# A change to a kernel

A Trainium2 kernel in raw Bass. Each change is traced through the code before it is run; then its result is given, and at the end why.

## The inputs

From the reference program:

~~~python
D_MODEL = 2048
BATCH = 1
SEQ = 512
DEPTH = 1
DEC_BATCH = 8
DEC_SEQ = 4
PAST_LEN = 4096
PAGE_SIZE = 128
MIX_A = D_MODEL // 2
MIX_B = D_MODEL - MIX_A
GDN_HEADS = 8
GDN_DK = MIX_A // GDN_HEADS
GDN_DV = MIX_A // GDN_HEADS
QK_W = GDN_HEADS * GDN_DK
QKV_W = 2 * QK_W + GDN_HEADS * GDN_DV
CONV_W = 4
CHUNK = 64
POOL_WINDOWS = (2, 4, 8, 16)
POOL_GROUPS = len(POOL_WINDOWS)
POOL_CH = MIX_B // POOL_GROUPS
POOL_BUF = max(POOL_WINDOWS) - 1
N_MEM = 256
X_HEADS = 4
X_HEAD_DIM = D_MODEL // X_HEADS
EPS = 1e-6
COL_ZA = QKV_W
COL_A = COL_ZA + GDN_HEADS * GDN_DV
COL_B = COL_A + GDN_HEADS
COL_U = COL_B + GDN_HEADS
COL_ZB = COL_U + MIX_B
IN_COLS = COL_ZB + MIX_B
kernel_name = "hymba_gdn_pool_memxattn_step"
_drawn_inputs = setup_inputs
def setup_inputs(seed: int = 0) -> dict:
    key = jax.random.key(seed)
    ks = jax.random.split(key, 26)
    f32 = jnp.float32
    n_l = DEPTH
    def nrm(k, shape, scale):
        return jax.random.normal(k, shape, f32) * scale
    def gain(k, shape):
        return 1.0 + 0.02 * jax.random.normal(k, shape, f32)
    dt = jnp.exp(jax.random.uniform(ks[11], (n_l, GDN_HEADS), f32, math.log(1e-3), math.log(1e-1)))
    dt_bias = dt + jnp.log(-jnp.expm1(-dt))
    a_log = jnp.log(jax.random.uniform(ks[12], (n_l, GDN_HEADS), f32, 1.0, 16.0))
    return {
        "x_prompt": nrm(ks[0], (BATCH, SEQ, D_MODEL), 1.0),
        "x_sample": nrm(ks[1], (DEC_BATCH, DEC_SEQ, D_MODEL), 1.0),
        "mem_prompt": nrm(ks[2], (BATCH, N_MEM, D_MODEL), 1.0),
        "cache_mem_k": nrm(ks[3], (n_l, DEC_BATCH, N_MEM, X_HEADS, X_HEAD_DIM), 1.0),
        "cache_mem_v": nrm(ks[4], (n_l, DEC_BATCH, N_MEM, X_HEADS, X_HEAD_DIM), 1.0),
        "state_delta": nrm(ks[5], (n_l, DEC_BATCH, GDN_HEADS, GDN_DK, GDN_DV), 0.1),
        "state_conv": nrm(ks[6], (n_l, DEC_BATCH, CONV_W - 1, QKV_W), 1.0),
        "state_pool": nrm(ks[7], (n_l, DEC_BATCH, POOL_BUF, MIX_B), 1.0),
        "norm_mix": gain(ks[8], (n_l, D_MODEL)),
        "w_in": nrm(ks[9], (n_l, D_MODEL, IN_COLS), D_MODEL ** -0.5),
        "conv_w": nrm(ks[10], (n_l, CONV_W, QKV_W), CONV_W ** -0.5),
        "a_log": a_log,
        "dt_bias": dt_bias,
        "gdn_norm": gain(ks[13], (n_l, GDN_DV)),
        "pool_w": nrm(ks[14], (n_l, POOL_GROUPS, POOL_CH, POOL_CH), POOL_CH ** -0.5),
        "pool_scale": gain(ks[15], (n_l, MIX_B)),
        "w_out": nrm(ks[16], (n_l, D_MODEL, D_MODEL), D_MODEL ** -0.5),
        "norm_mem": gain(ks[17], (n_l, D_MODEL)),
        "norm_cross": gain(ks[18], (n_l, D_MODEL)),
        "w_cq": nrm(ks[19], (n_l, D_MODEL, D_MODEL), D_MODEL ** -0.5),
        "w_ck": nrm(ks[20], (n_l, D_MODEL, D_MODEL), D_MODEL ** -0.5),
        "w_cv": nrm(ks[21], (n_l, D_MODEL, D_MODEL), D_MODEL ** -0.5),
        "w_co": nrm(ks[22], (n_l, D_MODEL, D_MODEL), D_MODEL ** -0.5),
        "norm_final": gain(ks[23], (D_MODEL,)),
    }
def setup_inputs(seed=0):
    import zlib
    import numpy as np
    out = dict(_drawn_inputs(seed))
    spreads = {}
    factors = {'gdn_norm': 7.543,
     'pool_scale': 8.0,
     'norm_mem': 2.824,
     'norm_cross': 8.0,
     'norm_final': 2.868}
    for name, (base, spread) in spreads.items():
        noise = np.random.default_rng([zlib.crc32(name.encode()), seed]).standard_normal(out[name].shape)
        drawn = base * np.exp(spread * noise) if base else spread * noise
        out[name] = jnp.asarray(drawn.astype(out[name].dtype))
    for name, factor in factors.items():
        out[name] = (out[name] * factor).astype(out[name].dtype)
    return out
~~~

## The kernel

This version passes the check below. Parts that the changes do not touch are left out, as marked.

~~~python
from contextlib import ExitStack
import numpy as np
import concourse.bass as bass
from concourse import mybir
F32 = mybir.dt.float32
F32R = mybir.dt.float32r
ALU = mybir.AluOpType
ACT = mybir.ActivationFunctionType
AX_X = mybir.AxisListType.X
P = 128
D = 2048
KT = D // P
# ... lines 13 to 15 left out
TOK = SEQ + NS
HALF = TOK // 2
HEADS = 8
# ... lines 19 to 60 left out
def constants():
# ... lines 62 to 76 left out
    for g, w in enumerate(WINDOWS):
        c[:, C_INV + 16 * g:C_INV + 16 * g + 16] = 1.0 / np.minimum(w, np.arange(16) + 1)
    c[:, C_EPS] = EPS
    c[:, C_LNQ] = -0.5 * np.log(P)
    c[:, C_REQ:] = (np.arange(NS)[None, :] // NT == np.arange(NB)[:, None]).reshape(1, NB * NS)
    return c
class Reused:
    def __init__(self, sem, left_at):
        self.sem, self.left_at = sem, left_at
    def at(self, v):
        return v + self.left_at
class Tiles:
    def __init__(self, wait, run):
        self.wait, self.run = wait, run
def build(nc, t):
    with ExitStack() as ctx:
        ARENA, ARENA_END = 16512, 229344
        def sem(name):
            return ctx.enter_context(nc.semaphore(name))
        def put(name, shape, dtype, at):
            return nc.alloc_sbuf_tensor_at(name, [P] + list(shape), dtype, offset=ARENA + 4 * at)
        def area(start, end):
            pos = [start]
            def take(name, shape, dtype=F32):
                n = int(np.prod(shape))
                o = put(name, shape, dtype, pos[0])
                pos[0] += -(-n // 8) * 8
                assert pos[0] <= end, (name, pos[0], end)
                return o
            take.pos = pos
            return take
        M_RAW = 0
        M_HIGH = M_RAW + 4 * D
        M_A = M_HIGH + 2 * D
        M_B = M_A + 2 * KT * TOK
        M_C = M_B + KT * TOK
        M_END = (ARENA_END - ARENA) // 32 * 8
        raw = [put(f"w_raw{i}", [KT, P], F32, M_RAW + i * D) for i in range(4)]
        low = [put(f"w_low{i}", [KT, P], F32R, M_RAW + i * D) for i in range(4)]
        high = [put(f"w_high{i}", [KT, P], F32R, M_HIGH + i * D) for i in range(2)]
        raw_wide = [put(f"w_raw_wide{i}", [KW, 512], F32, M_RAW + i * D) for i in range(4)]
        low_wide = [put(f"w_low_wide{i}", [KW, 512], F32R, M_RAW + i * D) for i in range(4)]
        high_wide = [put(f"w_high_wide{i}", [KW, 512], F32R, M_HIGH + i * D) for i in range(2)]
        a_hi = put("a_hi", [KT, TOK], F32R, M_A)
        a_lo = put("a_lo", [KT, TOK], F32R, M_A + KT * TOK)
        keep = area(M_C, M_END)
        cst = keep("cst", [NCONST])
        gain = keep("gain", [NGAIN])
        convw = keep("convw", [4, 3, HEADS])
        cols = keep("cols", [4, 5, HEADS])
        stat = keep("stat", [16])
        M_W = keep.pos[0]
        M_HIMIX = M_END - KT * TOK
        M_DELTA = M_W + 3400
        M_ROWS = M_END - 576
        ident = cst[:, C_ID:C_ID + P]
        ones = cst[:, C_ONE:C_ONE + P]
        eps_col = cst[:, C_EPS:C_EPS + 1]
        pj = ctx.enter_context(nc.psum_tensor("pj", [P, 4, 512], F32))
        dk = ctx.enter_context(nc.psum_tensor("dk", [P, 4, 512], F32))
        xT_d = nc.dram_tensor("xT_scratch", [KT, P, TOK], F32, kind="Internal").ap()
        x2T_d = nc.dram_tensor("x2T_scratch", [KT, P, TOK], F32, kind="Internal").ap()
        kT_d = nc.dram_tensor("kT_scratch", [KT, P, MEM], F32, kind="Internal").ap()
        row_d = nc.dram_tensor("row_scratch", [2, HEADS, TOK], F32, kind="Internal").ap()
        def at_least(eng, s, v):
            if not (isinstance(v, int) and v <= 0):
                if isinstance(s, Reused):
                    eng.wait_ge(s.sem, s.at(v))
                else:
                    eng.wait_ge(s, v)
        w_loaded = [sem(f"w_loaded{i}") for i in range(4)]
# ... lines 148 to 153 stand in the diff
        COUNT = {"mem": 8, "head": 8, "pool": 4, "out": 4, "cq": 4, "co": 4}
        w_in, w_out, w_cq, w_ck, w_cv, w_co = (t[n].rearrange("o (k p) n -> p (o k) n", p=P)
                                               for n in ("w_in", "w_out", "w_cq", "w_ck", "w_cv", "w_co"))
        def source(stage, j, q, v=False):
            if stage == "mem":
                return (w_cv if v else w_ck)[:, KW * q:KW * q + KW, bass.ds((j - 4 if v else j) * 512, 512)]
            if stage == "head":
                return w_in[:, :, bass.ds(j * P + q * MIX, P)]
            if stage == "pool":
                return w_in[:, :, bass.ds(j * 256 + (COL_ZB if q < 2 else COL_U) + (q % 2) * P, P)]
            return {"out": w_out, "cq": w_cq, "co": w_co}[stage][:, :, bass.ds(j * 512 + q * P, P)]
        def load_ahead(sp, stage, j, q, v=False):
            n = FIRST[stage] + j
            if q == 0:
                src = source(stage, j, 3, v)
            elif isinstance(j, int) and j + 1 == COUNT[stage]:
                if stage == "co":
                    return
                src = source(STAGES[STAGES.index(stage) + 1], 0, q - 1)
            else:
                src = source(stage, j + 1, q - 1, v or (isinstance(j, int) and j == 3))
            at_least(sp, tile_done, 4 * n + q)
            wide = stage == "mem" and not (j + 1 == COUNT[stage] and q > 0)
            dst = (raw_wide if wide else raw)[(q + 3) % 4]
            sp.dma_start(dst[:], src).then_inc(w_loaded[(q + 3) % 4], 16)
        def is_mem(n):
            return isinstance(n, int) and n < FIRST["head"]
        def cast_high(act, stage, j, q):
            n = FIRST[stage] + j + q // 4
            q = q % 4
# ... lines 184 to 190 stand in the diff
            n = FIRST[stage] + j + q // 4
            q = q % 4
            if isinstance(n, int) and 4 * n >= NTILE:
                return
# ... lines 195 to 219 stand in the diff
            return pj[:, 2 * (q % 2):2 * (q % 2) + 2, 0:HALF] if n_tok == TOK else pj[:, 2 * (q % 2), 0:n_tok]
        def halves(x):
            return x.rearrange("p (b n) -> p b n", b=2)
        hm_hi = put("hm_hi", [KT, MEM], F32R, M_B)
        hm_lo = put("hm_lo", [KT, MEM], F32R, M_B + KT * MEM)
        vrow = put("vrow", [2, P], F32, M_A)
        scrow = put("scrow", [QKV], F32, M_W)
        sct = put("sct", [3, HEADS, NB, 3], F32, M_END - 3 * HEADS * NB * 3)
        take = area(M_W, M_END - 576)
        xin = [take(f"xin{i}", [D]) for i in range(2)]
        xst = take("xst", [D])
        xsm = put("xsm", [D], F32, M_A + KT * TOK)
        xts = take("xts", [KT, P])
        kts = take("kts", [4, MEM])
        mst = take("mst", [2, 512])
        const_loaded, vec_loaded, vec_turned, vec_ready = (sem(n) for n in (
            "const_loaded", "vec_loaded", "vec_turned", "vec_ready"))
        x_loaded, squared, rooted, inverted, x_scaled = (sem(n) for n in (
            "x_loaded", "squared", "rooted", "inverted", "x_scaled"))
        x_turned = sem("x_turned")
        x_high = sem("x_high")
        x_bank = sem("x_bank")
        xts_stored, kts_stored, m_turned, kts_ready, mst_stored = (sem(n) for n in (
            "xts_stored", "kts_stored", "m_turned", "kts_ready", "mst_stored"))
        mem1_loaded = sem("mem1_loaded")
        MEM_GROUPS, KEY_GROUPS = 8, 4
        def banks_before(n):
            return 0 if n == 0 else 8 * (n - 1)
        def x_stats(act, n, src, rows):
            if n == 1:
                act.wait_ge(mem1_loaded, 16)
            else:
                act.wait_ge(x_loaded, 16 * max(n, 1))
            xs, o = (xsm, 4) if n == 1 else (xst, 0)
            if n != 1:
                at_least(act, x_turned, banks_before(n))
            act.activation(xs[0:rows, :], src[0:rows, :], ACT.Square,
                           accum_out=stat[0:rows, o:o + 1]).then_inc(squared, 1)
            act.wait_ge(squared, n + 1)
            if n == 0:
                act.wait_ge(const_loaded, 16)
            act.activation(stat[0:rows, o + 1:o + 2], stat[0:rows, o:o + 1], ACT.Sqrt, scale=1.0 / D,
                           bias=eps_col[0:rows, :]).then_inc(rooted, 1)
        def x_scale(dve, n, src, rows):
            xs, o = (xsm, 4) if isinstance(n, int) and n == 1 else (xst, 0)
            dve.wait_ge(rooted, n + 1)
            dve.reciprocal(stat[0:rows, o + 2:o + 3], stat[0:rows, o + 1:o + 2]).then_inc(inverted, 1)
            dve.wait_ge(inverted, n + 1)
            dve.tensor_scalar(xs[0:rows, :], src[0:rows, :], stat[0:rows, o + 2:o + 3], None, ALU.mult).then_inc(x_scaled, 1)
        def x_turn(pe, src, c, slot, part, rows):
            at_least(pe, x_bank, c - 1)
            for m in range(4):
                k = 4 * part + m
                mm = pe.transpose(dk[:, slot % 3, m * rows:(m + 1) * rows], src[0:rows, k * P:(k + 1) * P],
                                  ident[0:rows, 0:rows])
            mm.then_inc(x_turned, 1)
        def x_take_high(act, c, slot, part, dst, lo, rows, g0):
            act.wait_ge(x_turned, c + 1)
            for m in range(4):
                k = 4 * part + m
                a = act.activation(dst[:, k, bass.ds(lo, rows)], dk[:, slot % 3, m * rows:(m + 1) * rows], ACT.Copy,
                                   scale=gain[:, g0 + k:g0 + k + 1])
            a.then_inc(x_high, 1)
        def x_take_low(dve, nhigh, slot, part, hi, dst, lo, rows, g0):
            dve.wait_ge(x_high, nhigh + 1)
            for m in range(4):
                k = 4 * part + m
                a = dve.scalar_tensor_tensor(dst[:, k, bass.ds(lo, rows)], dk[:, slot % 3, m * rows:(m + 1) * rows],
# ... lines 288 to 334 left out
        def multiply_mem(pe, j, q, steps):
            w = 4 * j + q
            pe.wait_ge(hi_cast, w + 1)
# ... lines 338 to 340 left out
            for wt, xs in ((high_wide[q % 2], (hm_hi, hm_lo)), (low_wide[q], (hm_hi,))):
                if len(xs) == 1:
                    pe.wait_ge(lo_split, w + 1)
                for k in range(KW):
                    for x in xs:
                        for m in range(2):
                            mm = pe.matmul(pj[:, 2 * (j % 2) + m, :], x[:, KW * q + k, m * P:(m + 1) * P], wt[:, k, :],
                                           start=(q == 0 and u == 0), stop=(q == 3 and u == 11))
                        if u == 11:
                            mm.then_inc(tile_done, 1)
                        for step in steps.get(u, ()):
                            step(pe)
                        u += 1
        def pe_mem(pe):
# ... lines 355 to 391 left out
            for j in range(MEM_GROUPS):
                for q in range(4):
                    steps = {}
                    if j == 0:
                        pe.wait_ge(x_bank, 2 * q + 2)
                        if q < 3:
                            steps = {2: [turn_mem(2 * q + 2)], 7: [turn_mem(2 * q + 3)]}
                    if 1 <= j <= 5:
                        steps = {3: [turn(j, 2 * q)], 9: [turn(j, 2 * q + 1)]}
                    if 1 <= j <= KEY_GROUPS and 1 <= q <= 2:
                        steps[6] = [turn_keys(j - 1, q - 1)]
                    if j == 7 and q == 0:
                        steps[6] = [turn_conv]
                    multiply_mem(pe, j, q, steps)
        def take_natural(eng, g, m):
            eng.wait_ge(tile_done, 4 * g + 4)
# ... lines 408 to 410 left out
            o, i = mst[:, m, :], pj[:, 2 * (g % 2) + m, :]
# ... lines 412 to 523 left out
        mixo = put("mixo", [KT, TOK], F32, M_B)
# ... lines 525 to 565 left out
        ab_raw = take("ab_raw", [KT, 16])
        ab_f = take("ab_f", [KT, 64])
        ab_hi = take("ab_hi", [KT, 64], F32R)
        ab_lo = take("ab_lo", [KT, 64], F32R)
# ... lines 570 to 598 left out
        def pe_rows(pe):
            pe.wait_ge(ab_low, 1)
            pe.wait_ge(vec_ready, 2)
            for k in range(KT):
                for m, (wt, x) in enumerate(((ab_hi, a_hi), (ab_hi, a_lo), (ab_lo, a_hi))):
                    for b in range(2):
                        mm = pe.matmul(dk[0:64, b, 0:HALF], wt[:, k, :], x[:, k, b * HALF:(b + 1) * HALF],
                                       start=(k == 0 and m == 0), stop=(k == KT - 1 and m == 2))
# ... lines 607 to 681 left out
        def pe_cols(pe):
            pe.wait_ge(row_ready, 1)
            for i, r in enumerate((r_g, r_beta, r_egl, r_nb)):
# ... lines 685 to 692 left out
        def pool_ext(pool, h, q):
            if isinstance(h, int) and h == 0 and q == 0:
# ... lines 695 to 705 left out
        def act_take(act, h, q):
            act.wait_ge(tile_done, 4 * (8 + h) + q + 1)
# ... lines 708 to 713 left out
            act.activation(ext[:, 3:3 + HALF], pj[:, b, 0:HALF], ACT.Copy)
            act.activation(ext[:, 3 + HALF:3 + SEQ], pj[:, b + 1, 0:SEQ - HALF], ACT.Copy)
            act.activation(ext_sample(ext)[:, :, 3:CSEG],
                           pj[:, b + 1, SEQ - HALF:HALF].rearrange("p (b t) -> p b t", b=NB), ACT.Copy).then_inc(pj_read, 1)
        def pe_ext(h, q):
            def step(pe):
                pe.wait_ge(ecol_ready, 3 * h + q + 1)
                pe.transpose(pj[0:3, 2 * (q % 2), 0:P], ext[:, SEQ:SEQ + 3], ident)
                pe.transpose(pj[0:24, 2 * (q % 2), P:2 * P], ecol[:].rearrange("p b j -> p (b j)"), ident).then_inc(ext_turned, 1)
            return step
        def act_st(act, h, q):
            act.wait_ge(ext_turned, 3 * h + q + 1)
            at_least(act, st_stored, 96 * h)
            act.activation(st[0:3, q, 0, :], pj[0:3, 2 * (q % 2), 0:P], ACT.Copy)
            act.activation(st[0:24, q, 1, :], pj[0:24, 2 * (q % 2), P:2 * P], ACT.Copy).then_inc(st_ready, 1)
# ... lines 729 to 980 left out
        def pe_delta(n):
# ... lines 982 to 1121 left out
            return [norms, gram, replicate, turn_v, Tiles(level16_p_wait, level16_p), Tiles(level16_u_wait, level16_u), Tiles(level32_p_wait, level32_p), Tiles(level32_u_wait, level32_u), Tiles(level64_p_wait, level64_p), Tiles(level64_u_wait, level64_u),
# ... lines 1123 to 1131 left out
        def delta_steps(n):
            steps = [{}, {}, {}, {}]
            for (q, k), f in zip(PLACE, pe_delta(n)):
                steps[q].setdefault(k, []).append(f)
            return steps
        def sp_delta(sp, n, q):
            if q == 0:
# ... lines 1139 to 1141 left out
                for i, o in enumerate((gcb, betab)):
# ... lines 1143 to 1157 left out
        def is_first(h):
            return isinstance(h, int) and h == 0
        def sp_heads(sp):
            def body(h):
                for q in range(4):
                    load_ahead(sp, "head", h, q)
# ... lines 1164 to 1176 left out
        def act_heads(act):
            def body(h):
                for q in range(4):
                    def cast():
                        cast_high(act, "head", h, q + 1)
# ... lines 1182 to 1200 left out
        def dve_heads(dve):
            def body(h):
                for q in range(4):
                    def split():
                        split_low(dve, "head", h, q + 1)
# ... lines 1206 to 1242 left out
        def pe_heads(pe):
            def body(h):
                steps = delta_steps(h - 1) if not is_first(h) else [{5: [pe_rows]}, {}, {}, {4: [pe_cols]}]
                for q in range(4):
                    if q > 0:
                        steps[q].setdefault(EXT_AT[q], []).append(pe_ext(h, q - 1))
                    at_least(pe, st_ready, (3 * h, 0, 3 * h + 1, 3 * h + 2)[q])
                    multiply(pe, "head", h, q, tokens(a_hi), tokens(a_lo), TOK, steps[q])
# ... lines 1251 to 1262 left out
        mix_hi = put("mix_hi", [KT, TOK], F32R, M_HIMIX)
        mix_lo = put("mix_lo", [KT, TOK], F32R, M_B)
# ... lines 1265 to 1302 left out
        def act_pool(act):
            def body(g):
                first = is_first(g)
                for q in range(4):
# ... lines 1307 to 1327 left out
                    act.wait_ge(tile_done, w + 1)
# ... lines 1329 to 1335 left out
                    act.activation(ux[:, BUF:BUF + HALF], pj[:, b, 0:HALF], ACT.Copy)
                    act.activation(ux[:, BUF + HALF:BUF + SEQ], pj[:, b + 1, 0:SEQ - HALF], ACT.Copy)
                    act.activation(u_sample(ux)[:, :, BUF:USEG],
                                   pj[:, b + 1, SEQ - HALF:HALF].rearrange("p (b t) -> p b t", b=NB), ACT.Copy)
                    act.activation(u_sample(ux)[:, :, 0:BUF],
                                   pj[:, b, HALF:HALF + NB * BUF].rearrange("p (b j) -> p b j", b=NB), ACT.Copy).then_inc(pj_read, 1)
            for g in range(NG):
                body(g)
        def act_ust(act, g, i):
            act.wait_ge(ux_turned, 2 * g + i + 1)
            at_least(act, ust_stored, 16 * 9 * (2 * g + i))
            act.activation(ust[0:BUF, 0, :], pj[0:BUF, 2 * i, 0:P], ACT.Copy)
            act.activation(ust[0:NS, 1, :], pj[0:NS, 2 * i, P:2 * P], ACT.Copy).then_inc(ust_ready, 1)
        MIX_PARTS = ((0, 4), (4, 8), (8, 14), (14, 16))
        def mix_take_high(act, m):
# ... lines 1351 to 1357 left out
            act.activation(mix_hi[:, a:b, :], mixo[:, a:b, :], ACT.Copy).then_inc(mix_high, 1)
        def mix_take_low(dve, m):
            a, b = MIX_PARTS[m]
            dve.wait_ge(mix_high, m + 1)
            dve.tensor_tensor(mix_lo[:, a:b, :], mixo[:, a:b, :], mix_hi[:, a:b, :].bitcast(F32), ALU.subtract).then_inc(mix_low, 1)
# ... lines 1363 to 1425 left out
        def pe_ux(g, i):
            def step(pe):
                pe.wait_ge(ucol_ready, 2 * g + i + 1)
                pe.transpose(pj[0:BUF, 2 * i, 0:P], ux[:, SEQ:SEQ + BUF], ident)
                pe.transpose(pj[0:NS, 2 * i, P:2 * P], ucol[:], ident).then_inc(ux_turned, 1)
# ... lines 1431 to 1444 left out
        def pe_pool(pe):
            def body(g):
                first = is_first(g)
                steps = delta_steps(HEADS - 1) if first else [{}, {}, {}, {}]
                if not first:
                    steps[0][9] = [pe_ux(g - 1, 1)]
                    steps[1][4] = [pe_map(g - 1)]
                steps[3].setdefault(2, []).append(pe_ux(g, 0))
                for q in range(4):
# ... lines 1454 to 1458 left out
                    if q >= 2:
                        pe.wait_ge(spool_loaded, 16 * g + 16)
                        pe.wait_ge(pj_read, w - 1)
                        pe.transpose(pj[:, 2 * (q % 2), HALF:HALF + NB * BUF], spool[0:NB * BUF, (q - 2) * P:(q - 1) * P],
                                     ident[0:NB * BUF, 0:NB * BUF]).then_inc(spool_turned, 1)
                    multiply(pe, "pool", g, q, tokens(a_hi), tokens(a_lo), TOK, steps[q])
# ... lines 1465 to 1474 left out
        (h_high, h_low, sqx_ready, acc_zero, acc_done) = (sem(n) for n in (
            "h_high", "h_low", "sqx_ready", "acc_zero", "acc_done"))
        def sp_residual(sp, stage, j, q):
            src = xT_d if stage == "out" else x2T_d
            r = (0 if stage == "out" else 16) + 4 * j + q
            if not (isinstance(r, int) and r < 2):
                sp.wait_ge(pj_read, 4 * FIRST[stage] + 4 * j + q - 1)
# ... lines 1482 to 1499 left out
            body(1)
            body(2)
            body(3)
        def sp_x2(sp, j, q):
            sp.dma_start(x2T_d[4 * j + q, :, :], x2[q % 2][:]).then_inc(x2_stored[q % 2], 16)
        def act_out(act):
            def body(j):
                for q in range(4):
                    cast_high(act, "out", j, q + 1)
                    if is_first(j) and q == 0:
                        act_ust(act, NG - 1, 1)
                        mix_take_high(act, 3)
                    i = 4 * j + q
                    act.wait_ge(pj_read, 80 + i + 1)
                    act.activation(a_hi[:, bass.ds(i, 1), :].rearrange("p o n -> p (o n)"), x2[q % 2][:], ACT.Copy,
                                   scale=gain[:, bass.ds(G_CROSS + i, 1)]).then_inc(h_high, 1)
                    at_least(act, acc_done, i)
                    act.activation(sqx[:], x2[q % 2][:], ACT.Square).then_inc(sqx_ready, 1)
            body(0)
            with act.Fori(1, 4) as j:
                body(j)
        def dve_out(dve):
            def body(j):
                for q in range(4):
                    if is_first(j) and q == 0:
                        dve_windows(dve, NG - 1, 1)
                    split_low(dve, "out", j, q + 1)
                    if is_first(j) and q == 0:
                        dve_map(dve, NG - 1)
                        mix_take_low(dve, 3)
                    i = 4 * j + q
                    dve.wait_ge(tile_done, 80 + i + 1)
                    dve.wait_ge(xr_loaded[q % 2], 32 * j + 16 * (q // 2) + 16)
                    at_least(dve, x2_stored[q % 2], 32 * j + 16 * (q // 2))
                    at_least(dve, sqx_ready, i - 1)
                    at_least(dve, h_low, i - 1)
                    dve.tensor_tensor(halves(x2[q % 2][:]), product(q), halves(xr[q % 2][:]), ALU.add).then_inc(pj_read, 1)
                    dve.wait_ge(h_high, i + 1)
                    dve.scalar_tensor_tensor(a_lo[:, bass.ds(i, 1), :].rearrange("p o n -> p (o n)"), x2[q % 2][:],
                                             gain[:, bass.ds(G_CROSS + i, 1)],
                                             a_hi[:, bass.ds(i, 1), :].rearrange("p o n -> p (o n)").bitcast(F32),
                                             ALU.mult, ALU.subtract).then_inc(h_low, 1)
            body(0)
            with dve.Fori(1, 4) as j:
                body(j)
        def pool_sum(pool, r0):
            if r0 == 0:
                pool.wait_ge(pooled, NG)
                pool.memset(acc[:], 0.0).then_inc(acc_zero, 1)
            else:
                pool.wait_ge(sv_done.sem, sv_done.at(8))
                pool.memset(acc[:], 0.0).then_inc(acc_zero, 1)
            pool.wait_ge(acc_zero, 1 if r0 == 0 else 2)
            def body(i):
                pool.wait_ge(sqx_ready, r0 + i + 1)
                at_least(pool, acc_done, r0 + i)
                pool.tensor_tensor(acc[:], acc[:], sqx[:], ALU.add).then_inc(acc_done, 1)
            body(0)
            with pool.Fori(1, 16) as i:
                body(i)
        def pe_out(pe):
            def split(m):
                return lambda pe: pe.wait_ge(mix_low, m)
            pe.wait_ge(ust_ready, 7)
            pe.wait_ge(mix_low, 2)
            for q in range(4):
                steps = {}
                if q == 0:
# ... lines 1568 to 1574 stand in the diff
        qx = put("qx", [KT, TOK], F32, M_B)
        col2 = put("col2", [16], F32, M_END - 64)
        rsb = put("rsb", [NS], F32, M_END - 48)
        own = put("own", [NB, NS], F32, M_END - 64 - NB * NS)
        req = put("req", [NB, NS], F32, M_END - 64 - 2 * NB * NS)
        own_loaded = Reused(vec_loaded, 16 * 8)
        sums_done, col2_root, col2_inv, col2_ready, qs_scaled = (sem(n) for n in (
            "sums_done", "col2_root", "col2_inv", "col2_ready", "qs_scaled"))
        def is_final(j):
            return isinstance(j, int) and j == 3
        def sp_cq(sp):
            def body(j):
                for q in range(4):
                    if is_final(j) and q > 0:
                        sp.wait_ge(tile_done, 4 * FIRST["cq"] + 4 * j + q)
                        load_half(sp, t["cache_mem_k"], (1, 1, 2)[q - 1], (0, 1, 0)[q - 1], KEYS_AT)
                    else:
                        load_ahead(sp, "cq", j, q)
                    if is_first(j) and q > 0:
                        if q == 1:
                            for i in range(2):
                                sp.wait_ge(x2_stored[i], 128)
                            sp.wait_ge(sums_done, 1)
                            sp.wait_ge(kts_stored, 64)
                            sp.wait_ge(mst_stored, 128)
                        if q < 3:
                            load_half(sp, t["cache_mem_k"], 0, q - 1, KEYS_AT)
                        else:
                            sp_ktb(sp, 0)
                            sp_ktb(sp, 1)
                    if is_final(j) and q == 0:
                        sp_vtb(sp, 0)
                        sp_vtb(sp, 1)
                    if is_first(j) and q == 0:
                        sp.wait_ge(pj_read, 96)
                        sp_x2(sp, 3, 3)
                        sp.wait_ge(tile_done, 96)
                        sp.dma_start(own[:], t["consts"][:, C_REQ:C_REQ + NB * NS].rearrange("p (b n) -> p b n", b=NB)).then_inc(
                            own_loaded.sem, 16)
            body(0)
            with sp.Fori(1, 3) as j:
                body(j)
            body(3)
        def act_cq(act):
            def body(j):
                for q in range(4):
                    if not (is_final(j) and q == 3):
                        cast_high(act, "cq", j, q + 1)
                    if is_first(j) and q == 1:
                        act.wait_ge(sums_done, 1)
                        act.activation(col2[:, 0:4], dk[:, 0, 0:4], ACT.Sqrt, scale=1.0 / D, bias=eps_col)
                        act.activation(rsb[:], dk[:, 1, 0:NS], ACT.Sqrt, scale=1.0 / D, bias=eps_col).then_inc(col2_root, 1)
                    act.wait_ge(tile_done, 96 + 4 * j + q + 1)
                    act.activation(halves(qx[:, bass.ds(4 * j + q, 1), :].rearrange("p o n -> p (o n)")), product(q),
                                   ACT.Copy).then_inc(pj_read, 1)
            body(0)
            with act.Fori(1, 3) as j:
                body(j)
            body(3)
        def dve_cq(dve):
            def body(j):
                for q in range(4):
                    if not (is_final(j) and q == 3):
                        split_low(dve, "cq", j, q + 1)
                    if is_first(j) and q == 1:
                        dve.wait_ge(col2_root, 1)
                        dve.reciprocal(col2[:, 0:4], col2[:, 0:4])
                        dve.reciprocal(rsb[:], rsb[:]).then_inc(col2_inv, 1)
                        dve.wait_ge(col2_inv, 1)
                        dve.tensor_scalar(col2[:, 0:4], col2[:, 0:4], XD ** -0.5, None, ALU.mult)
                        dve.tensor_scalar(rsb[:], rsb[:], XD ** -0.5, None, ALU.mult).then_inc(col2_ready, 1)
                        dve.wait_ge(own_loaded.sem, own_loaded.at(16))
                        dve.wait_ge(col2_ready, 1)
                        dve.tensor_tensor(req[:], own[:], rsb[:].unsqueeze(1).to_broadcast([P, NB, NS]),
                                          ALU.mult).then_inc(qs_scaled, 1)
            body(0)
            with dve.Fori(1, 3) as j:
                body(j)
            body(3)
            for i in range(2):
                dve.wait_ge(x2_stored[i], 128)
            dve.wait_ge(pj_read, 112)
            dve.wait_ge(qs_scaled, 1)
        def token_sums(pe, first):
            pe.wait_ge(acc_done, 16 if first else 32)
            for i in range(4):
                pe.matmul(dk[:, 0, i:i + 1], acc[:, i * P:(i + 1) * P], ones[:, 0:1], start=True, stop=True)
            if first:
                pe.matmul(dk[:, 1, 0:NS], ones, acc[:, SEQ:TOK], start=True, stop=True).then_inc(sums_done, 1)
            else:
                pe.matmul(dk[S_, 0, 4:5], acc[:, SEQ:TOK], ones[:, 0:1], start=True, stop=True).then_inc(sums_done, 1)
# ... lines 1666 to 1672 stand in the diff
                for q in range(4):
                    multiply(pe, "cq", j, q, tokens(a_hi), tokens(a_lo))
        take = area(M_W, M_END - 64 - 2 * NB * NS)
        prb = take("prb", [4, MEM])
        ptb = take("ptb", [2, SEQ])
        prt = take("prt", [2, XH, NS])
        prs = take("prs", [MEM])
        m8 = take("m8", [16])
        M_MASKED = take.pos[0]
        qmb = [take(f"qmb{i}", [KT, NS]) for i in range(2)]
        pmb = [put(f"pmb{i}", [2, XH, NS], F32, M_MASKED + i * 2 * XH * NS) for i in range(4)]
        svr = take("svr", [XD])
        assert take.pos[0] >= M_W + 6 * TOK
        ktb = [take(f"ktb{i}", [DT, MEM]) for i in range(2)]
        vtb = [take(f"vtb{i}", [2, XD]) for i in range(2)]
        kct = [[put(f"kct{i}_{h}", [DT, MEM], F32, M_A + i * KT * TOK + h * DT * MEM) for h in range(XH)] for i in range(2)]
        SLOTS = ("w", "raw_a", "raw_b", "high", "hi_end", "lo_end")
        kv = {"w": take("kv_w", [2, D]), "raw_a": put("kv_raw_a", [2, D], F32, M_RAW),
              "raw_b": put("kv_raw_b", [2, D], F32, M_RAW + 2 * D), "high": put("kv_high", [2, D], F32, M_HIGH),
              "hi_end": put("kv_hi_end", [2, D], F32, M_A + 8 * TOK),
              "lo_end": put("kv_lo_end", [2, D], F32, M_A + KT * TOK + 8 * TOK)}
        kv_loaded = {name: sem(f"kv_{name}_loaded") for name in SLOTS}
        KEYS_AT = (("w", 1), ("raw_a", 1), ("raw_b", 1), ("high", 1), ("hi_end", 1), ("lo_end", 1), ("w", 2), ("raw_b", 2))
        VALUES_AT = (("raw_a", 2), ("high", 2), ("hi_end", 2), ("lo_end", 2), ("w", 3), ("raw_b", 3), ("high", 3), ("w", 4))
        def load_half(sp, cache_of, b, m, places):
            slot, _ = places[b]
            sp.dma_start(kv[slot][:, m, :], cache_of[0, b, m * P:(m + 1) * P, :, :].rearrange("p h d -> p (h d)")).then_inc(
                kv_loaded[slot], 16)
        def loaded(pe, b, places):
            slot, use = places[b]
            pe.wait_ge(kv_loaded[slot], 32 * use)
        m4 = put("m4", [16], F32, M_END - 16)
        ktb_loaded = [sem(f"ktb_loaded{i}") for i in range(2)]
        vtb_loaded = [sem(f"vtb_loaded{i}") for i in range(2)]
        kc_turned = Reused(t0_done, HEADS)
        sk_done = Reused(p1_done, 3 * HEADS)
        svr_turned = Reused(kk_done, HEADS)
        prs_turned = Reused(v_turned, HEADS)
        sv_done = Reused(tu_done, 3 * HEADS)
        sc_done = Reused(ks_done, 3 * HEADS)
        p_turned = Reused(vn_done, 4 * HEADS)
        cx_done = Reused(so_done, 4 * HEADS)
        kct_a = Reused(p1_ready, 3 * HEADS)
        svr_a = Reused(sq_done, HEADS)
        qm_ready = Reused(lt_ready, HEADS)
        pm_ready = Reused(masked, HEADS)
        exp_s = Reused(ln_done, HEADS)
        prt_ready = Reused(rn_done, HEADS)
        sv_high = Reused(d_exp, HEADS)
        exp_p = Reused(eg_ready, HEADS)
        ptb_a = Reused(oln_done, HEADS)
        cx_high = Reused(rno_ready, HEADS)
        kct_v = Reused(u_next, 3 * HEADS)
        nmax_s = Reused(d_ready, HEADS)
        prs_ready = Reused(kq_normed, HEADS)
        ctx_low_s = Reused(qg_ready, HEADS)
        mx_done = Reused(at_ready, HEADS)
        nmax = Reused(u_ready, HEADS)
        prb_ready = Reused(kd_ready, HEADS)
        ptb_v = Reused(vb_ready, HEADS)
        cx_low = Reused(r_ready, 3 * HEADS)
        rcp_p = Reused(vn_ready, 4 * HEADS)
        rcp_s = Reused(hc_ready, HEADS)
        mm_s = Reused(comp_ready, HEADS)
        def sp_attention(sp):
            keys, values = t["cache_mem_k"], t["cache_mem_v"]
            def load(cache_of, b, places):
                for m in range(2):
                    load_half(sp, cache_of, b, m, places)
            sp.wait_ge(tile_done, 112)
# ... lines 1743 to 1771 left out
        def turned_at(u):
            return (dk[:, 0:2, :], dk[:, 2:4, :], pj[:, 2:4, :])[u % 3]
        def pe_sample_keys(pe):
# ... lines 1775 to 1784 left out
            def scores(b):
# ... lines 1786 to 1788 left out
                for d in range(DT):
                    for h in range(XH):
                        mm = pe.matmul(pj[h * NS:(h + 1) * NS, 0, 0:MEM], qmb[b % 2][:, DT * h + d, :], kct[b % 2][h][:, d, :],
# ... lines 1792 to 1805 left out
        def queries(dve, b):
            at_least(dve, sk_done, b - 1)
            dve.tensor_tensor(qmb[b % 2][:], qx[:, :, SEQ:TOK], req[:, b:b + 1, :].to_broadcast([P, KT, NS]),
# ... lines 1809 to 1825 left out
        def pe_attention(pe):
# ... lines 1827 to 1846 left out
            def context(h, ds):
# ... lines 1848 to 1851 left out
                for d in ds:
                    at_least(pe, cx_low, 4 * h + d - 1)
                    for m in range(2):
                        mm = pe.matmul(pj[:, 2 + d % 2, :], vtb[h % 2][:, m, d * P:(d + 1) * P], ptb[:, m, :], start=(m == 0), stop=(m == 1))
                    mm.then_inc(cx_done.sem, 1)
            def values(b):
                pe.wait_ge(pm_ready.sem, pm_ready.at(b + 1))
                loaded(pe, b, VALUES_AT)
                for m in range(2):
                    for h in range(XH):
                        mm = pe.matmul(pj[h * NS:(h + 1) * NS, 0, :], pmb[b % 4][:, m, h, :],
# ... lines 1863 to 1869 left out
            for m in range(2):
                mm = pe.transpose(pj[:, 1, m * P:(m + 1) * P], prs[:, m * P:(m + 1) * P], ident)
# ... lines 1872 to 1891 left out
            for d in range(DT):
                mm = pe.transpose(pj[:, 1, d * P:(d + 1) * P], svr[:, d * P:(d + 1) * P], ident)
# ... lines 1894 to 1897 left out
        svt = pj[:, 1, :].rearrange("p (d h n) -> p d h n", d=DT, h=XH)
        def act_attention(act):
            act.wait_ge(tile_done, 112)
# ... lines 1901 to 1903 left out
            act.activation(prs[:], pj[:, 0, 0:MEM], ACT.Exp, bias=m8[:, 1:2], accum_out=m8[:, 2:3]).then_inc(exp_s.sem, 1)
# ... lines 1905 to 1913 left out
            act.activation(prt[:].rearrange("p m h n -> p (m h n)"), pj[:, 1, 0:MEM], ACT.Copy).then_inc(prt_ready.sem, 1)
            for h in range(XH):
# ... lines 1916 to 1920 left out
                else:
                    act.wait_ge(sv_done.sem, sv_done.at(8))
                    act.activation(svr[:], pj[:, 0, :], ACT.Copy).then_inc(svr_a.sem, 1)
                    cast_high(act, "co", 0, 0)
                for d in range(DT):
# ... lines 1926 to 1929 left out
                    act.activation(a_hi[:, DT * h + d, 0:SEQ], pj[:, 2 + d % 2, :], ACT.Copy).then_inc(cx_high.sem, 1)
        def dve_attention(dve):
            dve.wait_ge(tile_done, 112)
# ... lines 1933 to 1936 left out
            dve.tensor_reduce(m8[:, 0:1], pj[:, 0, 0:MEM], AX_X, ALU.max).then_inc(mm_s.sem, 1)
# ... lines 1938 to 1956 left out
            for h in range(XH):
# ... lines 1958 to 1971 left out
                for d in range(DT):
# ... lines 1973 to 1978 left out
                    dve.tensor_tensor(a_lo[:, DT * h + d, 0:SEQ], pj[:, 2 + d % 2, :], a_hi[:, DT * h + d, 0:SEQ].bitcast(F32),
                                      ALU.subtract).then_inc(cx_low.sem, 1)
        xg = put("xg", [KT, TOK], F32, M_B)
# ... lines 1982 to 2014 left out
        def act_co(act):
# ... lines 2016 to 2032 left out
            for n in range(5):
                rows = P if n < 4 else NS
                for c in (0, 2):
                    act.wait_ge(y_turned.sem, y_turned.at(4 * n + c + 1))
                    at_least(act, y_stored[n % 2], 16 * (n // 2))
                    act.activation(yb[n % 2][0:rows, c * 512:(c + 1) * 512], pj[0:rows, c, :], ACT.Copy,
                                   scale=rs3[0:rows, n:n + 1]).then_inc(y_act, 1)
        def dve_co(dve):
            def body(j):
                for q in range(4):
                    split_low(dve, "co", j, q + 1)
                    i = 4 * j + q
                    dve.wait_ge(tile_done, 112 + i + 1)
# ... lines 2046 to 2057 left out
            for n in range(5):
                rows = P if n < 4 else NS
                for c in (1, 3):
                    dve.wait_ge(y_turned.sem, y_turned.at(4 * n + c + 1))
                    at_least(dve, y_stored[n % 2], 16 * (n // 2))
                    dve.tensor_scalar(yb[n % 2][0:rows, c * 512:(c + 1) * 512], pj[0:rows, c, :], rs3[0:rows, n:n + 1], None,
                                      ALU.mult).then_inc(y_dve.sem, 1)
        def pe_co(pe):
            pe.wait_ge(ctx_low_s.sem, ctx_low_s.at(1))
            pe.wait_ge(cx_low.sem, cx_low.at(16))
            with pe.Fori(0, 4) as j:
                for q in range(4):
                    multiply(pe, "co", j, q, tokens(a_hi), tokens(a_lo))
            pe.wait_ge(xg_ready, 16)
            pe.wait_ge(pj_read, 128)
            for n in range(5):
                rows = P if n < 4 else NS
                if n == 1:
                    token_sums(pe, False)
                for c in range(4):
# ... lines 2078 to 2082 left out
                    for m in range(4):
                        mm = pe.transpose(pj[0:rows, c, m * P:(m + 1) * P], xg[:, 4 * c + m, n * P:n * P + rows], ident)
# ... lines 2085 to 2135 left out
def kernel(**inputs):
# ... lines 2137 to 2146 left out
    for i, (name, shape) in enumerate(OUTPUTS):
# ... lines 2148 to 2151 left out
~~~

## The check

Each version is built for the chip and then run in the instruction-level simulator with its race detector on. The run must end, and the outputs must be finite and agree with the reference within bounds. A version can fail by a data race, a semaphore race, a deadlock, NaN or inf, wrong values, a read of memory that it has not written, or a refusal by the build. The simulator fills memory that was never written with NaN and refuses most reads of bytes that still belong to an earlier tile.

## Change 1, to the kernel above

~~~diff
--- before.py
+++ after.py
@@ -148,6 +148,7 @@
         hi_cast = sem("hi_cast")
         lo_split = sem("lo_split")
         tile_done = sem("tile_done")
+        high_used = sem("high_used")
         pj_read = sem("pj_read")
         STAGES = ("mem", "head", "pool", "out", "cq", "co")
         FIRST = {"mem": 0, "head": 8, "pool": 16, "out": 20, "cq": 24, "co": 28}
@@ -184,7 +185,10 @@
             if isinstance(n, int) and 4 * n >= NTILE:
                 return
             act.wait_ge(w_loaded[q], 16 * n + 16)
-            at_least(act, tile_done, 4 * n + q - 1)
+            if is_mem(n) or (isinstance(n, int) and 4 * n + q < 4 * FIRST["head"] + 2):
+                at_least(act, tile_done, 4 * n + q - 1)
+            else:
+                at_least(act, high_used, 4 * n + q - 1 - 4 * FIRST["head"])
             hi, w = (high_wide, raw_wide) if is_mem(n) else (high, raw)
             act.activation(hi[q % 2][:], w[q][:], ACT.Copy).then_inc(hi_cast, 1)
         def split_low(dve, stage, j, q):
@@ -195,25 +199,31 @@
             dve.wait_ge(hi_cast, 4 * n + q + 1)
             lo, w, hi = (low_wide, raw_wide, high_wide) if is_mem(n) else (low, raw, high)
             dve.tensor_tensor(lo[q][:], w[q][:], hi[q % 2][:].bitcast(F32), ALU.subtract).then_inc(lo_split, 1)
-        def multiply(pe, stage, j, q, xh, xl, n_tok=TOK, steps=None):
+        def multiply(pe, stage, j, q, xh, xl, n_tok=TOK, steps=None, by_k=False):
             w = 4 * (FIRST[stage] + j) + q
             steps = steps or {}
-            pe.wait_ge(lo_split, w + 1)
+            pe.wait_ge(hi_cast, w + 1)
             at_least(pe, pj_read, 4 * FIRST["head"] - 4 if is_first(j) and stage == "head" and q == 0 else w - 1)
             parts = [(0, HALF), (HALF, HALF)] if n_tok == TOK else [(0, n_tok)]
-            for k in range(KT):
-                for m, (wt, x) in enumerate(((high[q % 2], xh), (high[q % 2], xl), (low[q], xh))):
-                    for b, (o, n) in enumerate(parts):
-                        if m == 2 and b == len(parts) - 1:
-                            for step in steps.get(k, ()):
-                                if isinstance(step, Tiles):
-                                    step.wait(pe)
-                        mm = pe.matmul(pj[:, 2 * (q % 2) + b, 0:n], wt[:, k, :], x(k, o, n),
-                                       start=(k == 0 and m == 0), stop=(k == KT - 1 and m == 2))
-                if k == KT - 1:
+            order = ([(high[q % 2], x, k) for k in range(KT) for x in (xh, xl)] + [(low[q], xh, k) for k in range(KT)]
+                     if not by_k else [p for k in range(KT) for p in ((high[q % 2], xh, k), (high[q % 2], xl, k), (low[q], xh, k))])
+            for u, (wt, x, k) in enumerate(order):
+                if u == (0 if by_k else 2 * KT):
+                    pe.wait_ge(lo_split, w + 1)
+                for b, (o, n) in enumerate(parts):
+                    if u % 3 == 2 and b == len(parts) - 1:
+                        for step in steps.get(u // 3, ()):
+                            if isinstance(step, Tiles):
+                                step.wait(pe)
+                    mm = pe.matmul(pj[:, 2 * (q % 2) + b, 0:n], wt[:, k, :], x(k, o, n),
+                                   start=(u == 0), stop=(u == 3 * KT - 1))
+                if u == (3 * KT - 2 if by_k else 2 * KT - 1):
+                    mm.then_inc(high_used, 1)
+                if u == 3 * KT - 1:
                     mm.then_inc(tile_done, 1)
-                for step in steps.get(k, ()):
-                    (step.run if isinstance(step, Tiles) else step)(pe)
+                if u % 3 == 2:
+                    for step in steps.get(u // 3, ()):
+                        (step.run if isinstance(step, Tiles) else step)(pe)
         def tokens(x):
             return lambda k, o, n: x[:, k, o:o + n]
         def product(q, n_tok=TOK):
@@ -1568,7 +1578,7 @@
                     steps = {1: [pe_ux(NG - 1, 1)], 6: [pe_map(NG - 1)], 7: [split(3)], 13: [split(4)]}
                 if q == 1:
                     pe.wait_ge(ust_ready, 8)
-                multiply(pe, "out", 0, q, tokens(mix_hi), tokens(mix_lo), TOK, steps)
+                multiply(pe, "out", 0, q, tokens(mix_hi), tokens(mix_lo), TOK, steps, q == 0)
             with pe.Fori(1, 4) as j:
                 for q in range(4):
                     multiply(pe, "out", j, q, tokens(mix_hi), tokens(mix_lo))
@@ -1666,7 +1676,7 @@
         def pe_cq(pe):
             pe.wait_ge(h_low, 15)
             multiply(pe, "cq", 0, 0, tokens(a_hi), tokens(a_lo), TOK,
-                     {14: [lambda pe: pe.wait_ge(h_low, 16)], 15: [lambda pe: token_sums(pe, True)]})
+                     {14: [lambda pe: pe.wait_ge(h_low, 16)], 15: [lambda pe: token_sums(pe, True)]}, True)
             for q in range(1, 4):
                 multiply(pe, "cq", 0, q, tokens(a_hi), tokens(a_lo))
             with pe.Fori(1, 4) as j:
~~~

### Trace

1. The hunks in order.
 - Hunk 1 adds semaphore `high_used`.
 - Hunk 2 makes `cast_high` wait on `high_used` instead of `tile_done` from tile 34 on (buffers `high[0..1]`).
 - Hunk 3 changes `multiply`. It starts after `hi_cast`, runs 32 high products, then waits on `lo_split` and runs 16 low ones. With `by_k` it keeps the old order. It increments `high_used` and runs steps every third product (banks `pj` 0..3).
 - Hunks 4 and 5 pass `by_k` for out tile (0,0) and cq tile (0,0).

2. Counting `high_used`. Head starts at tile 32, and every `multiply` adds 1. Once tile w's high products end, the value is w-31.
 - The cast of tile N refills the buffer of tile N-2, so it needs N-33. The code waits for `4 * n + q - 1 - 4 * FIRST["head"]`, which is N-33.
 - N=34 needs 1 (tile 32), N=80 needs 47 (tile 78), and N=127 needs 94 (tile 125).
 - N=32 and N=33 use `tile_done` 31 and 32, covering mem tiles 30 and 31, which never touch `high_used`.
 - A register `n` fails both `isinstance` tests and takes the new branch. The mem stage needs an integer `n` for `is_mem` to select the wide views. The boundary is exact.

3. Which matmul carries the increments?
 - Plain order: u=31 is the last high product and u=47 the last overall.
 - `by_k`: k=15 occupies u=45, 46, 47. The last high read is u=46, which is 3*16-2.
 - Both increments follow the `b` loop, so they sit on the second half. The Trainium skill's TensorE page says matmuls complete in program order, so the increment covers all earlier reads. The two increments land on different instructions.

4. Products and flags. Plain order gives (hi,xh),(hi,xl) for 16 k, then (lo,xh) for 16 k: 48 products per bank, the same set as before. `start` is u==0 in each bank and `stop` is u==47. Only the fp32 summation order changes. In pool, the `spool` transpose precedes u==0 in its bank, as before.

5. Does the high buffer have another reader? Yes: `split_low` reads `hi[q % 2]`. Before, `tile_done` of tile N implied `lo_split` N+1, because the wait came first. Now u=31 precedes `pe.wait_ge(lo_split, w + 1)`. So `high_used` says nothing about the DVE read, and the cast of N+2 could overwrite `high` under the split of N. Loading does not help: tile N+2's load only waits for `tile_done` N-1. Something in ACT's own order has to close this.

6. ACT order, stage by stage.
 - cq: each trip casts N+1 and then does `act.wait_ge(tile_done, 96 + 4 * j + q + 1)`, tile N done. The cast of N+2 comes a trip later, so the split of N is ordered through `tile_done`. Example: tile 98's cast follows `tile_done` 97, which required `lo_split` 97. Closed.
 - out: the trip casts N+1 and then waits for `pj_read` 80+i+1. DVE posts it after `dve.wait_ge(tile_done, 80 + i + 1)`. Tile 82's cast therefore follows tile 80's end. Closed.
 - pool: `act.wait_ge(tile_done, w + 1)` stands in each trip. The cast line is left out, but a cast of w+1 in trip w cannot precede the previous trip's wait for tile w-1, which is what it needs.
 - head: `cast` in trip q is for q+1, and `act_take` waits for `4 * (8 + h) + q + 1`. If each trip takes its own tile, the previous trip's take closes the hazard. The call order is left out.
 - co: cast 112 comes after `sv_done`, far beyond tile 110. The body of `act_co` is left out.

7. Do PE reads lose an order once the leading `lo_split` wait is gone? Tile 32 now reads `a_hi` and `a_lo` after `hi_cast` 33 and `pj_read` 28, without `lo_split` 33. The last printed token turns are in mem group 5, and groups 6 and 7 still wait on `lo_split` up to 32. The DVE page says the Vector queue is in order, and the low takes that free `x_bank` precede those splits provided they are placed near their turns. That placement is left out, but the turns end two groups earlier. No failure shows.

8. Low weights: `low[q]` is first read at u=32 in plain order, directly after the wait, and at u=2 in `by_k`, after the wait at u=0. Raw slot reload still waits for `tile_done`, which covers both split and low reads.

9. Late-arriving operands.
 - out (0,0): PE waits for `mix_low` 2 (k<8), step 7 waits for 3 before k=8, and step 13 for 4 before k=14. In `by_k`, u=23 ends k=7 and u=41 ends k=13. Plain order would have read k=8 before the wait for 3, and `by_k` prevents that. Tiles q=1..3 start after all of it.
 - cq (0,0): `h_low` 15 covers k 0..14, step 14 runs after u=44, and k=15 starts at u=45. `token_sums` at step 15 follows u=47.
 - co: `cx_low` 16 and `ctx_low_s` precede the first tile, covering both operands.

10. Steps. u%3==2 for u=2..47 gives indices 0..15 once each, with the same number of matmuls between steps. `Tiles` waits still sit before the last half's matmul and runs after it. In plain order steps 0..9 (u≤29) precede the `lo_split` wait. `pe_rows` at step 5 has waits on `ab_low` and `vec_ready`; `pe_ext` waits on `ecol_ready`; `pe_ux` on `ucol_ready`; `pe_cols` on `row_ready`. None names `lo_split`.

11. PSUM: the first product still waits for `pj_read` w-1, so tile w finds its pair of banks read out from tile w-2. Tile 32 waits for 28 and tile 33 for 32. `st_ready` waits before head tiles are unchanged.

12. Deadlock? PE waits for `hi_cast` w+1. That cast needs tile w-2's high part, which was issued earlier. The split of w needs only that cast, and PE reaches its wait later than before. Steps 0..9 no longer wait for a split. Each new wait is weaker or later than the one it replaces, so no cycle appears.

13. `high_used` has one incrementing engine and is never cleared. One more semaphore counts against the 256 on the core, of which some are reserved; the total cannot be formed from the printed lines.

14. Weighing: the riskiest access is the cast of tile N+2 over `high[q % 2]` while DVE still subtracts from it. The new semaphore does not order it, but ACT's own `tile_done` and `pj_read` waits do in cq, out and pool, and `act_take` likely does in head. Hidden head and co bodies leave a race possible. The semaphore total is a lesser doubt. A pass is forecast.

Verdict before the run: it passes the check (chance of passing: 70 in 100).

### Result

The version passed the check. It also gave the right result on a Trainium2 chip.

## Why change 1 passed

A near version read memory that it had not written, or went out of bounds:

~~~text
RuntimeError: Attempt to read data for sbuf tensor mix_hi_150 (id: 107) accessed memory that's uninitialized
~~~

From that version to this one:

~~~diff
--- before.py
+++ after.py
@@ -200,5 +200,5 @@
             lo, w, hi = (low_wide, raw_wide, high_wide) if is_mem(n) else (low, raw, high)
             dve.tensor_tensor(lo[q][:], w[q][:], hi[q % 2][:].bitcast(F32), ALU.subtract).then_inc(lo_split, 1)
-        def multiply(pe, stage, j, q, xh, xl, n_tok=TOK, steps=None):
+        def multiply(pe, stage, j, q, xh, xl, n_tok=TOK, steps=None, by_k=False):
             w = 4 * (FIRST[stage] + j) + q
             steps = steps or {}
@@ -206,7 +206,8 @@
             at_least(pe, pj_read, 4 * FIRST["head"] - 4 if is_first(j) and stage == "head" and q == 0 else w - 1)
             parts = [(0, HALF), (HALF, HALF)] if n_tok == TOK else [(0, n_tok)]
-            order = [(high[q % 2], x, k) for k in range(KT) for x in (xh, xl)] + [(low[q], xh, k) for k in range(KT)]
+            order = ([(high[q % 2], x, k) for k in range(KT) for x in (xh, xl)] + [(low[q], xh, k) for k in range(KT)]
+                     if not by_k else [p for k in range(KT) for p in ((high[q % 2], xh, k), (high[q % 2], xl, k), (low[q], xh, k))])
             for u, (wt, x, k) in enumerate(order):
-                if u == 2 * KT:
+                if u == (0 if by_k else 2 * KT):
                     pe.wait_ge(lo_split, w + 1)
                 for b, (o, n) in enumerate(parts):
@@ -217,5 +218,5 @@
                     mm = pe.matmul(pj[:, 2 * (q % 2) + b, 0:n], wt[:, k, :], x(k, o, n),
                                    start=(u == 0), stop=(u == 3 * KT - 1))
-                if u == 2 * KT - 1:
+                if u == (3 * KT - 2 if by_k else 2 * KT - 1):
                     mm.then_inc(high_used, 1)
                 if u == 3 * KT - 1:
@@ -1578,5 +1579,5 @@
                 if q == 1:
                     pe.wait_ge(ust_ready, 8)
-                multiply(pe, "out", 0, q, tokens(mix_hi), tokens(mix_lo), TOK, steps)
+                multiply(pe, "out", 0, q, tokens(mix_hi), tokens(mix_lo), TOK, steps, q == 0)
             with pe.Fori(1, 4) as j:
                 for q in range(4):
@@ -1676,5 +1677,5 @@
             pe.wait_ge(h_low, 15)
             multiply(pe, "cq", 0, 0, tokens(a_hi), tokens(a_lo), TOK,
-                     {14: [lambda pe: pe.wait_ge(h_low, 16)], 15: [lambda pe: token_sums(pe, True)]})
+                     {14: [lambda pe: pe.wait_ge(h_low, 16)], 15: [lambda pe: token_sums(pe, True)]}, True)
             for q in range(1, 4):
                 multiply(pe, "cq", 0, q, tokens(a_hi), tokens(a_lo))
~~~

The change moves all high products of a tile ahead of the low ones, except in the two tiles that pass `by_k`. The most fragile place is the first `out` tile, whose operands arrive while it runs. `pe.wait_ge(mix_low, 2)` covers `MIX_PARTS` (0, 4) and (4, 8), so k 0 to 7. The steps `7: [split(3)]` and `13: [split(4)]` let in k 8 to 13 and 14 to 15.

Steps fire after every third product. With all high products first, k=8 is read at u=16 and k=14 at u=28, but `split(3)` runs after u=23 and `split(4)` after u=41. The near version had that order, and its run stopped on an uninitialized read of `mix_hi`. The message does not name the slice, likely one of those late parts.

The argument `q == 0` selects the `by_k` order. There k=7 ends at u=23 and k=13 at u=41, so each wait precedes its k. The rule comes from the code: a wait placed by step index guards only the reads issued after it.

The first `cq` tile has the same shape. Plain order reads k=15 at u=30, before the wait on `h_low` 16 that follows u=44; `True` restores the order. That fault alone was not run.

The trace in hindsight. The forecast was right. Step 9 decided it: it recounted u=23 and u=41 against the `mix_low` waits and named the read of k=8 ahead of its wait. Step 5 found the other real risk, that `high_used` does not cover the Vector read of `high`, and step 6 closed it from printed waits in cq and out. Its head, pool and co parts, and the placement of the low takes in step 7, rested on left-out lines. The pass shows no race there in the simulator, and the build settles the doubt over the semaphore total in step 13. The right result on the chip is consistent with this but does not prove every order.

To carry over. When a product loop is reordered, recount for each call with waits hung on step indices at which product each operand slice is first read, and check that its wait is issued earlier. When a buffer's release moves to an earlier semaphore, check what still orders its other readers.
